# A change to a kernel

A Trainium2 kernel in raw Bass. Each change is traced through the code before it is run; then its result is given, and at the end why.

## The inputs

From the reference program:

~~~python
D_MODEL = 1024
BATCH = 1
SEQ = 1024
DEPTH = 1
DEC_BATCH = 8
DEC_SEQ = 1
PAST_LEN = 2048
PAGE_SIZE = 128
H_A = 4
HD_A = 64
G_B = 4
CHUNK_B = 128
W_B = 256
H_C = 4
HD_C = 64
DILATED_PAIRS = ((128, 1), (512, 4), (2048, 16))
WINDOW_C = 2048
N_BUCKETS = 32
MAX_DIST = 2048
POOL_WINDOWS = (2, 4, 8, 16)
G_D = 4
C_D = 64
POOL_BUF = 15
N_BRANCH = 4
MIX_W = 256
Q_BLOCK = 128
D_IN = 3 * H_A * HD_A + H_A + 2 * W_B + 3 * H_C * HD_C + G_D * C_D
N_EXPERTS = 16
N_GROUPS = 4
TOP_K = 2
D_EXPERT = 256
ALPHA = (2 * DEPTH) ** 0.25
BETA = (8 * DEPTH) ** -0.25
LN_EPS = 1e-5
NEG_INF = -1e30
kernel_name = 'hybrid_fox_gmlp_dilated_pool_moe_step'
~~~

The reference program's inputs, by name, type and shape:

~~~text
x_prompt: float32 [1, 1024, 1024]
x_sample: float32 [8, 1, 1024]
cache_k_a: float32 [1, 160, 128, 4, 64]
cache_v_a: float32 [1, 160, 128, 4, 64]
cache_logf_a: float32 [1, 160, 128, 4]
state_k_c: float32 [1, 8, 2048, 4, 64]
state_v_c: float32 [1, 8, 2048, 4, 64]
state_pool_d: float32 [1, 8, 15, 256]
page_table: int32 [8, 16]
w_in: float32 [1, 1024, 2308]
b_forget: float32 [1, 4]
sgu_ln_g: float32 [1, 256]
sgu_ln_b: float32 [1, 256]
w_spatial: float32 [1, 4, 128, 128]
b_spatial: float32 [1, 4, 128]
t5_table: float32 [32, 4]
w_pool: float32 [1, 4, 64, 64]
pool_scale: float32 [1, 256]
w_gate: float32 [1, 1024, 4096]
b_gate: float32 [1, 4, 1024]
w_branch: float32 [1, 4, 256, 1024]
w_out: float32 [1, 1024, 1024]
ln1_g: float32 [1, 1024]
ln1_b: float32 [1, 1024]
w_router: float32 [1024, 16]
b_router: float32 [16]
w1: float32 [1, 16, 1024, 256]
w3: float32 [1, 16, 1024, 256]
w2: float32 [1, 16, 256, 1024]
ln2_g: float32 [1, 1024]
ln2_b: float32 [1, 1024]
~~~

## The kernel

This version passes the check below. Parts that the changes do not touch are left out, as marked.

~~~python
import math
from contextlib import ExitStack
import numpy as np
import concourse.bass as bass
from concourse import mybir
F32 = mybir.dt.float32
F32R = mybir.dt.float32r
I32 = mybir.dt.int32
U32 = mybir.dt.uint32
ALU = mybir.AluOpType
ACT = mybir.ActivationFunctionType
AX = mybir.AxisListType
P = 128
D = 1024
KD = D // P
SEQ = 1024
NT = SEQ // P
NB = 8
# ... lines 19 to 22 left out
H = 4
HD = 64
W = 256
NE = 16
# ... lines 27 to 31 left out
SCALE = HD ** -0.5
# ... lines 33 to 49 left out
def build(nc, a):
    ctx = ExitStack()
    with ctx:
# ... lines 53 to 58 left out
        GOES_ON = {
# ... lines 60 to 64 left out
            "vc3": ("qd0", 128), "os": ("softplus", 2), "x2": ("v_done", 1), "vo": ("lpre", 1), "heads": ("ltot", 1),
        }
        def S(name):
            name = GOES_ON.get(name, (name, 0))[0]
            if name not in sems:
                sems[name] = ctx.enter_context(nc.semaphore(name))
            return sems[name]
        def N(name, count):
            return GOES_ON[name][1] + count
# ... lines 74 to 77 left out
        VR = QK + 16384
        PD = VR + 8192
        BI = PD + 8192
# ... lines 81 to 88 left out
        va = at(VR, [P, NT, W])
        vp = at(VR, [P, NT, 512])
        fb = at(BI, [P, H, SEQ])
# ... lines 92 to 98 left out
        ident = at(o, [P, P]); o += 512
# ... lines 100 to 108 left out
        lf = at(o, [P, NT + 1, H]); o += 144
        lpre = at(o, [P, NT, H]); o += 128
# ... lines 111 to 118 left out
        lgb = at(o, [P, 32]); o += 128
# ... lines 120 to 125 left out
        lfs = at(o, [P, 2, NB, 16, H]); o += 4096
        qb = at(o, [P, 2, W]); o += 2048
        pA, pC = at(o, [P, NB * 17 * H + 32]), at(o + 2304, [P, NB * 4 * H + 32]); o += 2304 + 640
        sA = pA[:, 0:NB * 17 * H].rearrange("p (b r h) -> p b r h", b=NB, h=H)
# ... lines 130 to 137 left out
        mx = at(o, [P, P]); o += 512
        mcol = at(o, [P, 1]); o += 32
        mrow = at(o, [P, 32]); o += 128
        dsum = at(o, [P, 32]); o += 128
        drec = at(o, [P, 32]); o += 128
        ltot = at(o, [P, 32]); o += 128
        trisA = at(o, [P, P]); o += 512
        ones = at(o, [P, P]); o += 512
        tri_neg = at(o, [P, P]); o += 512
        ones_neg = at(o, [P, P]); o += 512
# ... lines 148 to 154 left out
        def pT_of(br, hh):
            return pT_even if hh == 0 else vp[:, :, W:2 * W] if br else pT_odd
# ... lines 157 to 165 left out
        ps = ctx.enter_context(nc.psum_tensor("ps", [P, 8, 512], F32))
        def pj_index(chunk, t):
            return PROJECTED.index((chunk, t))
        VFA_DONE = pj_index("vfa", NT - 1) + 1
        W_FREE = {2: 9, 3: VFA_DONE, 4: 27}
        PAIRS = [(j, hp) for j in range(NT // 2) for hp in range(H // 2)]
        UNITS = [(2 * j + a_, hp) for j, hp in PAIRS for a_ in range(2)]
        WIDE = [sum(qt >= 4 for qt, _ in UNITS[:u]) for u in range(2 * len(PAIRS) + 1)]
# ... lines 174 to 183 stand in the diff
        oH, oL = at(QK, [P, 4, 2, TOK], F32R), at(OT, [P, 4, 2, TOK], F32R)
        wg, wL = at(BI + 4608, [P, 2, WM + 1]), at(BI + 4608, [P, 2, WM + 1], F32R)
        wH = [at(PSB, [P, WM], F32R), at(RING + TOKB, [P, WM], F32R)]
        assert BI + 4608 + 8 * (WM + 1) <= TMP and 8 * WM // 2 + 512 <= 8192
        sg = at(BI + 256, [P, 2, CH])
        prod = at(BI + 256 + 8 * CH, [P, CH])
        WORDER = RORDER
        BATCHES = ((0, 4), (4, 7), (7, 9))
# ... lines 192 to 226 left out
        for nm, shape, dt in (("before", [P, P], F32), ("ones2", [P, P], F32), ("valid", [P, 9], F32), ("tileno", [P, OVER], F32),
                              ("brow", [P, 16], F32), ("first", [P, 16], F32), ("base", [P, 16], F32), ("token", [P, 9], F32)):
# ... lines 229 to 244 left out
        for nm, shape, dt in (("gsc", [P, 9, 4], F32), ("gin", [P, 9, 4], F32), ("gsum", [P, 9], F32), ("grec", [P, 9], F32), ("g0", [P, 9], F32), ("top", [P, 9], F32),
# ... lines 246 to 264 left out
        def emit_sp2(sp):
            def merge_weights(first, last):
                with sp.Fori(first // 2, last // 2) as i:
# ... lines 268 to 277 left out
            sp.dma_start(ln1[0][:], a["ln1_g"].to_broadcast([P, D])).then_inc(S("wo"), 16)
            sp.dma_start(ln1[1][:], a["ln1_b"].to_broadcast([P, D])).then_inc(S("wo"), 16)
            merge_weights(26, 32)
            for nm in ("before", "valid", "tileno", "first", "base", "token"):
                sp.dma_start(rt[nm][:], a[nm]).then_inc(S("rc"), 16)
            sp.dma_start(rt["brow"][:], a["b_router"].to_broadcast([P, NE])).then_inc(S("rc"), 16)
# ... lines 284 to 306 left out
            def load_w13(m, src):
                half = m % 2
# ... lines 309 to 365 left out
            sp.dma_start(ln2[:, 0, :], a["ln2_g"].to_broadcast([P, D])).then_inc(S("ln2"), 16)
            sp.dma_start(ln2[:, 1, :], a["ln2_b"].to_broadcast([P, D])).then_inc(S("ln2"), 16)
# ... lines 368 to 384 left out
        def emit_pe2(pe, mm, tr):
# ... lines 386 to 446 left out
            def positions(b):
# ... lines 448 to 452 left out
                mm(ps[:, 6 + b % 2, 384:384 + w], rt["ones2"][:], m_, start=True, stop=True).then_inc(S("pos"), 1)
# ... lines 454 to 471 left out
            def x_transposes(q):
                u = q % 2
                pe.wait_ge(S(f"xg{u}"), 16 * (q // 2 + 1))
                for half in range(2):
                    if q >= 1:
                        pe.wait_ge(S("xl"), N("xl", 2 * (q - 1) + half + 1))
# ... lines 478 to 480 left out
            def hidden(q):
# ... lines 482 to 484 left out
                for half in range(2):
                    j = (2 * q + half) % 3
                    pe.wait_ge(S("xl"), N("xl", 2 * q + half + 1))
                    pe.wait_ge(S("w13l"), N("w13l", 2 * q + half + 1))
# ... lines 489 to 522 left out
        def emit_act2(act):
# ... lines 524 to 536 left out
            def merged_high(s):
# ... lines 538 to 541 left out
                act.copy(mring[:, s % 3, :, 0:r], mT[:, :, t * P:t * P + r]).then_inc(S("mhi"), 1)
# ... lines 543 to 545 left out
            for k in range(KD):
                act.wait_ge(S(f"wo1_{k // 4}"), 16)
                act.copy(wo_hi[1][:, k, :], wo_raw[1][:, k, :]).then_inc(S("wo1h"), 1)
# ... lines 549 to 586 left out
            def rows_high(q):
# ... lines 588 to 590 left out
                for half in range(2):
                    act.wait_ge(S("xtr"), N("xtr", 2 * q + half + 1))
# ... lines 593 to 599 left out
            def h_evict(q):
# ... lines 601 to 603 left out
                act.copy(hT[:, q % 2].rearrange("p f r -> p (f r)"), ps[:, 6 + q % 2, 0:2 * P]).then_inc(S("hT"), 1)
# ... lines 605 to 644 left out
        def emit_dve2(dve, link, last_norm):
            dve.sem_inc(S("mp"), 2)
# ... lines 647 to 652 left out
            def split_out_weights(k, done):
# ... lines 654 to 657 left out
                dve.tensor_tensor(lo, raw, hi.bitcast(F32), ALU.subtract).then_inc(S("wo0s"), 1)
            def merge_weight(i, n, u, last):
# ... lines 660 to 675 left out
                dve.sem_inc(S("merge_free"), 1)
# ... lines 677 to 695 left out
            dve.sem_inc(S("merged"), 1)
            def merged_low(s):
# ... lines 698 to 701 left out
                dve.tensor_tensor(mL[:, :, t * P:t * P + r], m, mring[:, s % 3, :, 0:r].bitcast(F32), ALU.subtract).then_inc(S("mlo"), 1)
# ... lines 703 to 711 left out
            dve.sem_inc(S("zeroed"), 1)
# ... lines 713 to 718 left out
            def normed(s):
# ... lines 720 to 727 left out
                dve.sem_inc(S("z"), 1)
# ... lines 729 to 753 left out
            def choose(b):
# ... lines 755 to 773 left out
                dve.tensor_tensor(cho4, cho4, R["gin"][:, sl].rearrange("p t g -> p (t g)").rearrange("p (n o) -> p n o", o=1)
                                  .to_broadcast([P, 4 * n, 4]), ALU.mult).then_inc(S("mask"), 1)
                dve.wait_ge(S("mask"), b + 1)
                link(dve.tensor_tensor(R["tmp"][:, sl], R["chosen"][:, sl], per_expert(R["first"][:], n), ALU.mult))
                link(dve.tensor_reduce(R["top"][:, sl], R["tmp"][:, sl], AX.X, ALU.max))
# ... lines 779 to 790 left out
                link(dve.tensor_copy(acc[:, sl, D + 2], R["top"][:, sl]))
            def place(b):
# ... lines 793 to 796 left out
                total = ps[:, 6 + b % 2, 384:384 + NE * n].rearrange("p (t e) -> p t e", e=NE)
# ... lines 798 to 804 left out
                dve.sem_inc(S("near"), 1)
# ... lines 806 to 811 left out
            def overflow():
# ... lines 813 to 829 left out
                dve.sem_inc(S("routed"), 1)
            def far_slots():
# ... lines 832 to 841 left out
                dve.sem_inc(S("far"), 1)
# ... lines 843 to 854 left out
            def w13_low(m):
                dve.wait_ge(S("w13h"), N("w13h", m + 1))
                raw, lo, hi = (w[:].rearrange("p k n -> p (k n)") for w in (w13_raw[m % 4], w13_lo[m % 3], w13_hi[m % 3]))
                dve.tensor_tensor(lo, raw, hi.bitcast(F32), ALU.subtract).then_inc(S("w13l"), 1)
            def rows_low(q):
# ... lines 860 to 863 left out
                first = float(NE - e) if e < NE else rt["first_e"][:, e - NE:e - NE + 1]
# ... lines 865 to 868 left out
                for half in range(2):
                    dve.wait_ge(S("xh"), N("xh", 2 * q + half + 1))
                    dve.tensor_tensor(xT_lo[u][:, 4 * half:4 * half + 4, :].rearrange("p k r -> p (k r)"),
                                      ps[:, 4 + half, :],
                                      xT_hi[u][:, 4 * half:4 * half + 4, :].bitcast(F32).rearrange("p k r -> p (k r)"), ALU.subtract).then_inc(S("xl"), 1)
# ... lines 874 to 947 left out
        def _(sp):
            sp.dma_start(ident[:], a["ident"]).then_inc(S("ident"), 16)
# ... lines 950 to 965 left out
            sp.dma_start(bfb[:], a["b_forget"].to_broadcast([P, H])).then_inc(S("cst"), 16)
            sp.dma_start(tri_neg[:], a["tri_neg"]).then_inc(S("cst"), 16)
            sp.dma_start(trisA[:], a["tri_after"]).then_inc(S("cst"), 16)
            sp.dma_start(causal[:], a["causal"]).then_inc(S("cst"), 16)
            sp.dma_start(gbB[:, 0, :], a["sgu_ln_g"].to_broadcast([P, W])).then_inc(S("cst"), 16)
            sp.dma_start(gbB[:, 1, :], a["sgu_ln_b"].to_broadcast([P, W])).then_inc(S("cst"), 16)
# ... lines 972 to 974 left out
            sp.dma_start(swb[0:NB, 0, :], a["w_spatial_00"].to_broadcast([NB, 4])).then_inc(S("cst"), 16)
            sp.dma_start(swb[0:NB, 1, :], a["b_spatial_0"].to_broadcast([NB, 4])).then_inc(S("cst"), 16)
# ... lines 977 to 1008 left out
            sp.dma_start(a["v_a_p"].rearrange("(t p) w -> p t w", p=P), va[:]).then_inc(S("out_va"), 16)
            sp.wait_ge(S("lf"), 1)
            sp.dma_start(a["lf_p"].rearrange("(t p) h -> p t h", p=P), lf[:, 0:NT, :]).then_inc(S("out_lf"), 16)
            sp.dma_start(a["lf_s"], lf[0:NB, NT, :]).then_inc(S("out_lf"), 16)
            sp.wait_ge(S("out_lf"), 32)
            sp.dma_start(lgb[:], a["lf_s"].rearrange("b h -> (b h)").rearrange("(o n) -> o n", o=1)
                         .to_broadcast([P, 32])).then_inc(S("lgb"), 16)
# ... lines 1016 to 1019 left out
            sp.wait_ge(S("pt_free1"), 16)
# ... lines 1021 to 1029 left out
            sample_out("qkc", [("k_c_s", 1028)])
            self_scores(1, sC[0:1, :, 3, :])
            store_nat("qkc", W, "k_c_p", None)
# ... lines 1033 to 1041 left out
        def _(pe):
            mm = nc.tensor.matmul
            def tr(out, in_, n=P):
                return nc.tensor.transpose(out, in_, ident[0:n, 0:n])
            def project(chunk, t):
# ... lines 1047 to 1055 left out
                for k in range(KD):
                    if t == NT:
                        for g in range(4):
                            c = slice(g * cw // 4, (g + 1) * cw // 4)
                            m = mm(ps[32 * g:32 * g + NB, j % 2, 0:cw // 4], xT[:, k, SEQ:TOK], w_ring[:, n % 2, k, c],
                                   start=(k == 0), stop=(k == KD - 1))
                    else:
                        m = mm(ps[:, j % 2, 0:cw], xT[:, k, t * P:(t + 1) * P], w_ring[:, n % 2, k, 0:cw],
# ... lines 1064 to 1069 left out
            for h in range(H):
                for q in range(3):
# ... lines 1072 to 1074 left out
                    mm(ps[:, 6 + n % 2, 0:384], t5[:, h:h + 1].to_broadcast([NBUCK + 1, P]), oh_rev[:, q * 384:(q + 1) * 384],
                       start=True, stop=True).then_inc(S("tb_mm"), 1)
            pe.wait_ge(S("tb_src"), 12)
            for i in range(4):
                m = mm(ps[:, 6, i * H:(i + 1) * H], oh_dec[:, i, :], t5[:], start=True, stop=True)
# ... lines 1080 to 1084 left out
            for g in range(4):
                if g >= 2:
                    pe.wait_ge(S("ob"), g - 1)
                elif g == 0:
                    pe.wait_ge(S("tb_src"), 13)
                mm(ps[:, 6 + g % 2, :].rearrange("p (t c) -> p t c", t=NT), wsp[:, g, :],
                   uv[:, 0:NT, W + 64 * g:W + 64 * g + 64], start=True, stop=True).then_inc(S("band_mm"), 1)
            pe.wait_ge(S("ob"), 5)
            for t in range(NT + 1):
# ... lines 1094 to 1096 left out
                for f in range(2):
                    m = tr(ps[:, 4 + t % 2, f * P:f * P + r], uv[0:r, t, f * P:(f + 1) * P], r)
                m.then_inc(S("ob_tr"), 1)
            def qk_transposes(chunk, t, base):
# ... lines 1101 to 1104 left out
                elif chunk == "qka":
                    pe.wait_ge(S("obT"), NT + 1)
                else:
                    pe.wait_ge(S("pt_free0"), 32)
                    pe.wait_ge(S("pt_free1"), 16)
                for f in range(4):
                    m = tr(ps[:, 4 + t % 2, f * P:(f + 1) * P], nat[:, t % 2, f * P:(f + 1) * P])
                m.then_inc(S(f"qk_tr_{chunk}"), 1)
            for t in TILE_ORDER[1:]:
                project("vfa", t)
            for i, t in enumerate(TILE_ORDER):
                if i:
                    project("qka", t)
                if i >= 2:
                    qk_transposes("qka", TILE_ORDER[i - 1], 0)
            qk_transposes("qka", 7, 0)
# ... lines 1121 to 1140 stand in the diff
                    qt, hp = UNITS[u]
                    L = P * (qt + 1)
                    if u:
                        pe.wait_ge(S("sc_free"), 32 * br + (2 * u if qt >= 4 else 2 * (u - 1)))
                    for c in range(0, L, 512):
                        e = min(L, c + 512)
                        for hh in range(2):
                            lo = 64 * hh
                            bank = 2 * hh + (c // 512 if qt >= 4 else u % 2)
                            m = mm(ps[:, bank, 0:e - c], qT[lo:lo + 64, hp, qt * P:(qt + 1) * P], kT[lo:lo + 64, hp, c:e],
# ... lines 1151 to 1153 left out
                    if br == 0:
                        for hh in range(2):
                            bank = 2 * hh + ((L - 1) // 512 if qt >= 4 else u % 2)
                            w = (L - P) % 512
                            mm(ps[:, bank, w:w + P], ident[:], causal[:], start=False, stop=True).then_inc(S("sc"), 1)
                def transposes(u, hh):
                    qt, hp = UNITS[u]
                    n = 2 * u + hh
                    pe.wait_ge(S("ex"), 32 * br + n + 1)
                    for c in range(1 + (qt >= 4)):
                        pe.wait_ge(S(f"pt_free{c}"), 32 * br + n if c == 0 else 16 * br + 2 * WIDE[u] + hh)
                        for k in range(4 * c, min(qt + 1, 4 * c + 4)):
                            m = tr(ps[:, 4 + c, (k % 4) * P:(k % 4 + 1) * P], pbuf[br][n % 4][:, k * P:(k + 1) * P])
                        m.then_inc(S(f"pt{c}"), 1)
                def values(i):
                    j, hp = PAIRS[i]
                    pe.wait_ge(S("rec"), 8 * br + i + 1)
                    pe.wait_ge(S("on"), 8 * br + i)
                    for a_ in range(2):
                        for hh in range(2):
                            col = 4 * (i % 2) + 2 * a_ + hh
                            mm(ps[64 * hh:64 * hh + 64, 7, a_ * P:(a_ + 1) * P], arec[:, col:col + 1].to_broadcast([P, 64]), ident[:],
# ... lines 1176 to 1178 left out
                    if j >= 2:
                        pe.wait_ge(S("pt_free1"), 16 * br + 2 * WIDE[2 * i + 2])
                    for k in range(2 * j + 2):
                        lo = 0 if k <= 2 * j else P
                        for hh in range(2):
                            m = mm(ps[64 * hh:64 * hh + 64, 6, lo:2 * P], v_of(k, 2 * hp + hh), pT_of(br, hh)[:, k, lo:2 * P],
                                   start=(k == 0), stop=(k == 2 * j + 1))
                    m.then_inc(S("pv"), 1)
# ... lines 1187 to 1191 left out
                    if u % 2 == 0 and u:
                        values(u // 2 - 1)
                    transposes(u, 0)
                    transposes(u, 1)
                tail()
                values(7)
            def bias_a():
# ... lines 1199 to 1209 stand in the diff
            def spread(br):
                pe.wait_ge(S("dmc"), br + 1)
                mm(ps[:, 6, P:P + 32], mcol[0:32, 0:1].to_broadcast([32, P]), ident[0:32, 0:32],
                   start=True, stop=True).then_inc(S("dmb"), 1)
            def total(br):
                pe.wait_ge(S("dsum"), br + 1)
                mm(ps[:, 6, 2 * P:2 * P + 32], ones[:], dsum[:], start=True, stop=True).then_inc(S("dtot"), 1)
            def values_a(s):
                b, half = s // 2, s % 2
                pe.wait_ge(S("dp"), 1)
                pe.wait_ge(S(f"vdma{s % 2}"), VD_A[s])
                if half == 0 and b >= 2:
                    pe.wait_ge(S("vo"), N("vo", b - 1))
                nr = 8 + half
                for r in range(nr):
                    a_, g = half * 8 + r, r % 4
                    w = (b * 17 + a_) * H
                    m = mm(ps[32 * g:32 * g + 32, 2 + b % 2, 0:W], pA[:, w:w + 32], kv[:, half, r, :],
                           start=(a_ < 4), stop=(a_ >= 13))
                m.then_inc(S("dv"), 1)
            def values_of_c(b, bank):
                pe.wait_ge(S("dp"), 2)
# ... lines 1232 to 1234 left out
                for r in range(4):
                    w = (b * 4 + r) * H
                    m = mm(ps[32 * r:32 * r + 32, bank, W:2 * W], pC[:, w:w + 32], values_c(b)[:, r, :], start=True, stop=True)
                m.then_inc(S("dv"), 1)
            def heads_out(br, bank):
                pe.wait_ge(S("vo"), N("vo", NB * (br + 1)))
                for b in range(NB):
                    for f in range(2):
# ... lines 1243 to 1259 stand in the diff
                if i >= 2:
                    qk_transposes("qkc", TILE_ORDER[i - 1], 0)
                decode_slot(i)
            qk_transposes("qkc", 7, 0)
            for i, t in enumerate(TILE_ORDER):
                project("vpd", t)
                decode_slot(9 + i)
            pe.wait_ge(S("bands"), 80)
            pe.wait_ge(S("evicted"), 45)
            for g in range(4):
# ... lines 1270 to 1273 left out
                mm(pg[:, 1:NT, :], bands[:, g, 1, :], vp[:, 1:NT, col], start=True, stop=False)
                mm(pg[:, 1:NT, :], bands[:, g, 2, :], vp[:, 0:NT - 1, col], start=False, stop=True)
                mm(pg[:, 0, :], bands[:, g, 0, :], vp[:, 0, col], start=True, stop=True).then_inc(S("band_mm"), 1)
            heads_out(0, 6)
            pe.wait_ge(S("dn"), 5)
            for t in range(NT + 1):
# ... lines 1280 to 1285 left out
                for f in range(2):
                    m = tr(ps[:, 4 + t % 2, f * P:f * P + r], src[:, f * P:(f + 1) * P], r)
                m.then_inc(S("d_tr"), 1)
            pe.wait_ge(S("dT"), NT + 1)
            for f in range(2):
                for c in range(3):
# ... lines 1292 to 1294 left out
                    mm(ps[:, n % 2, 0:CH], wpb[:, f, :], dT[:, f, c * CH:(c + 1) * CH],
# ... lines 1296 to 1305 left out
            attention(1, bias_c, lambda k, h: vp[:, k, h * 64:h * 64 + 64], side_c, lambda: None)
            emit_pe2(pe, mm, tr)
        @block.scalar
        def _(act):
            def evict(chunk, t):
# ... lines 1311 to 1314 left out
                if t == NT:
                    q = CHUNKS[chunk][1] // 4
                    if chunk == "vfa":
                        act.wait_ge(S("cleared"), 2)
                        act.copy(fa[0:NB, NT, :], ps[96:96 + NB, j % 2, q - H:q])
                    for g in range(4):
# ... lines 1321 to 1323 left out
                        else:
                            m = act.copy(s_nat[0:NB, SC[chunk] + g * q:SC[chunk] + (g + 1) * q], src)
# ... lines 1326 to 1331 left out
                if chunk in ("qka", "qkc"):
                    if i >= 3:
                        act.wait_ge(S(f"qk_tr_{chunk}"), i - 2)
                        act.wait_ge(S(f"st{t % 2}"), 16 * (t // 2 + 4 * (chunk == "qkc")))
                    elif chunk == "qkc":
                        act.wait_ge(S(f"st{t % 2}"), 16 * 4)
                    act.copy(nat[:, t % 2, :], src).then_inc(S("evicted"), 1)
                elif chunk == "vfa":
# ... lines 1340 to 1342 left out
                    act.copy(va[:, t, :], src[:, 0:W])
                    act.copy(fa[:, t, :], src[:, W:W + H]).then_inc(S("evicted"), 1)
                else:
                    if i == 1:
                        act.wait_ge(S("pv"), 8)
                        act.wait_ge(S("out_va"), 16)
                    act.copy(vp[:, t, :], src).then_inc(S("evicted"), 1)
# ... lines 1350 to 1353 left out
            for n in range(12):
                h, q = n // 3, n % 3
                act.wait_ge(S("tb_mm"), n + 1)
                act.copy(tb_src[:, h, q * 384:(q + 1) * 384], ps[:, 6 + n % 2, 0:384]).then_inc(S("tb_src"), 1)
            act.wait_ge(S("tb_mm"), 13)
            act.copy(bC[:].rearrange("p s h -> p (s h)"), ps[:, 6, 0:16]).then_inc(S("tb_src"), 1)
# ... lines 1360 to 1364 left out
            act.activation(fae[:], faz[:], ACT.Exp, scale=-1.0).then_inc(S("softplus"), 1)
# ... lines 1366 to 1369 left out
            def values_out(b):
                act.wait_ge(S("dv"), 2 * b + 2)
                act.copy(vo[:, b, :], ps[:, 2 + b % 2, 0:W]).then_inc(S("vo"), 1)
            def attention(br):
                def weights(u, hh):
                    qt, hp = UNITS[u]
                    n = 2 * u + hh
                    p_ = pbuf[br][n % 4][:, 0:P * (qt + 1)]
                    act.wait_ge(S("sc_free"), 32 * br + n + 1)
                    act.activation(p_, p_, ACT.Exp, scale=-1.0, bias=am[:, n % 8:n % 8 + 1],
                                   accum_out=asum[:, n % 8:n % 8 + 1]).then_inc(S("ex"), 1)
                def blocks(u, hh):
                    qt, hp = UNITS[u]
                    nb = min(4, qt + 1)
                    act.wait_ge(S("pt0"), 32 * br + 2 * u + hh + 1)
                    if u >= 2 and u % 2 == 0:
# ... lines 1386 to 1411 stand in the diff
                values_ready(9 + i)
            for n in range(6):
                f, c = n // 3, n % 3
                act.wait_ge(S("po_mm"), n + 1)
                act.activation(oT[:, 3, f, c * CH:(c + 1) * CH], ps[:, n % 2, 0:CH], ACT.Copy,
                               scale=psc[:, f:f + 1]).then_inc(S("oDn"), 1)
            act.wait_ge(S("oDn"), 6)
            act.sem_inc(S("oD"), 1)
            attention(1)
            emit_act2(act)
        @block.vector
        def _(dve):
            n_chain = [0]
            def link(ins):
                n_chain[0] += 1
                ins.then_inc(S("dve_chain"), 1)
                dve.wait_ge(S("dve_chain"), n_chain[0])
            link(dve.memset(t5[NBUCK:NBUCK + 1, :], 1.0))
            dve.sem_inc(S("cleared"), 1)
            link(dve.memset(fa[:], 0.0))
            dve.sem_inc(S("cleared"), 1)
            dve.memset(ones[:], 1.0)
            dve.memset(ones_neg[:], -1.0)
            dve.memset(mx[:], 0.0)
# ... lines 1436 to 1438 left out
            dve.sem_inc(S("cleared"), 1)
# ... lines 1440 to 1443 left out
            dve.sem_inc(S("idx"), 1)
# ... lines 1445 to 1455 left out
            link(dve.reciprocal(rs[:], rs[:]))
            for t in range(NT + 1):
                r = rows(t)
                v = uv[0:r, t, W:2 * W]
                link(dve.tensor_scalar(v, v, mv[0:r, t, 0:1], rs[0:r, t:t + 1], ALU.subtract, ALU.mult))
                link(dve.tensor_tensor(v, v, gbB[0:r, 0, :], ALU.mult))
                link(dve.tensor_tensor(v, v, gbB[0:r, 1, :], ALU.add))
            dve.sem_inc(S("v_done"), 1)
            for g in range(4):
                dve.wait_ge(S("band_mm"), g + 1)
                u = uv[:, 0:NT, 64 * g:64 * g + 64]
                dve.scalar_tensor_tensor(u, ps[:, 6 + g % 2, :].rearrange("p (t c) -> p t c", t=NT),
                                         bsp[:, g:g + 1], u, ALU.add, ALU.mult).then_inc(S("ob"), 1)
# ... lines 1469 to 1471 left out
            dve.tensor_tensor(uv[0:NB, NT, 0:W], uv[0:NB, NT, 0:W], st_s[0:NB, :], ALU.mult).then_inc(S("ob"), 1)
# ... lines 1473 to 1481 left out
            link(dve.memset(sA[:, :, 16, :], NEG))
            def self_score(br, lo):
                link(dve.tensor_tensor(sd[0:NB, :], s_nat[0:NB, lo:lo + W], s_nat[0:NB, lo + W:lo + 2 * W], ALU.mult))
                link(dve.tensor_reduce(selfs[0:NB, br, :], sd[0:NB, :].rearrange("p (h d) -> p h d", h=H), AX.X, ALU.add))
                dve.sem_inc(S("self"), 1)
            dve.wait_ge(S("evicted"), pj_index("qka", NT) + 1)
            self_score(0, 0)
            link(dve.tensor_reduce(sel[:], ident[:].rearrange("p (g j) -> p j g", g=4)[:, 0:H, :], AX.X, ALU.add))
            dve.wait_ge(S("lfg"), 16 * NB)
            link(dve.memset(lfs[:, :, :, 15, :], 0.0))
            link(dve.tensor_copy(lfs[:, 0, :, 0:15, :], lfg[:, :, 1:16, :]))
            cur = 0
            for d in (1, 2, 4, 8):
                dve.tensor_copy(lfs[:, 1 - cur, :, 16 - d:16, :], lfs[:, cur, :, 16 - d:16, :])
                link(dve.tensor_tensor(lfs[:, 1 - cur, :, 0:16 - d, :], lfs[:, cur, :, 0:16 - d, :],
                                       lfs[:, cur, :, d:16, :], ALU.add))
                cur = 1 - cur
            assert cur == 0
            dve.tensor_tensor(ltot[:].rearrange("p (b h) -> p b h", b=NB), lfs[:, 0, :, 0, :], lfg[:, :, 0, :],
                              ALU.add).then_inc(S("ltot"), 1)
            def key_sums(s):
                b, half = s // 2, s % 2
                dve.wait_ge(S("kq"), s + 1)
                dve.tensor_reduce(sA[:, b, half * 8:half * 8 + 8, :], kq[half][:].rearrange("p r (h d) -> p r h d", h=H),
                                  AX.X, ALU.add).then_inc(S("ks"), 1)
            def key_sums_c(b):
                dve.wait_ge(S("kq"), 16 + b + 1)
                dve.tensor_reduce(sC[:, b, 0:3, :], kc[:, b % 2].rearrange("p r (h d) -> p r h d", h=H),
                                  AX.X, ALU.add).then_inc(S("ks"), 1)
            for i in range(5):
                key_sums(i)
            def qk_evict(chunk, first=1, last=8):
                for i in range(first, last + 1):
                    t = TILE_ORDER[i]
                    dve.wait_ge(S(f"qk_tr_{chunk}"), i)
                    if i == 1 and chunk == "qka":
                        dve.wait_ge(S("out_vb"), 16)
                    src = ps[:, 4 + t % 2, :].rearrange("p (f r) -> p f r", f=4)
                    dve.tensor_scalar(qT[:, :, t * P:(t + 1) * P], src[:, 0:2, :], SCALE, None, ALU.mult)
                    link(dve.tensor_copy(kT[:, :, t * P:(t + 1) * P], src[:, 2:4, :]))
                    dve.sem_inc(S(f"qkT_{chunk}"), 1)
            dve.wait_ge(S("evicted"), VFA_DONE)
            fz = fa[:].rearrange("p t h -> p t h")
            link(dve.tensor_tensor(fz, fz, bfb[:].rearrange("p (o h) -> p o h", o=1).to_broadcast([P, NT + 1, H]), ALU.add))
# ... lines 1526 to 1528 left out
            link(dve.scalar_tensor_tensor(lf[:], fa[:], 0.0, fal[:], ALU.min, ALU.subtract))
            dve.sem_inc(S("lf"), 1)
            link(dve.memset(lpre[:, 0, :], 0.0))
            for t in range(1, NT):
                link(dve.tensor_tensor(lpre[:, t, :], lpre[:, t - 1, :], lf[:, t - 1, :], ALU.add))
            dve.sem_inc(S("lpre"), 1)
            key_sums(5)
            key_sums(6)
# ... lines 1537 to 1545 stand in the diff
                    for hh in range(2):
                        src = ps[64 * hh:64 * hh + 64, bank, 384 + 16 * f:400 + 16 * f].rearrange("p (b h) -> p b h", h=2)[:, :, hh]
                        m = dve.tensor_copy(oT[64 * hh:64 * hh + 64, 2 * br, f, SEQ:TOK], src)
                link(m)
                dve.sem_inc(S("so"), 1)
            def attention(br, bias_of, side):
                def shifted(u, hh):
                    qt, hp = UNITS[u]
                    L = P * (qt + 1)
                    n = 2 * u + hh
                    dve.wait_ge(S("sc"), 32 * br + n + 1)
                    if n >= 4:
                        dve.wait_ge(S("pt0" if UNITS[u - 2][0] < 4 else "pt1"),
                                    32 * br + n - 3 if UNITS[u - 2][0] < 4 else 16 * br + 2 * WIDE[u - 2] + hh + 1)
                    elif br and n == 2:
                        for x in range(2):
                            dve.wait_ge(S(f"st{x}"), 16 * NT)
                        dve.wait_ge(S("sd_vpd"), 16)
                        dve.wait_ge(S("out"), 16 * 5)
                    bank = 2 * hh if qt >= 4 else 2 * hh + u % 2
                    src = ps[:, bank:bank + 1 + (qt >= 4), :].rearrange("p a b -> p (a b)")[:, 0:L]
                    dve.tensor_tensor_reduce(out=pbuf[br][n % 4][:, 0:L], in0=src, in1=bias_of(2 * hp + hh, qt), scale=-1.0,
                                             scalar=3.0e38, op0=ALU.add, op1=ALU.min,
                                             accum_out=am[:, n % 8:n % 8 + 1]).then_inc(S("sc_free"), 1)
                def blocks(u, hh):
# ... lines 1571 to 1579 stand in the diff
                    col = 4 * (i % 2)
                    dve.reciprocal(arec[:, col:col + 4], asum[:, col:col + 4]).then_inc(S("rec"), 1)
# ... lines 1582 to 1588 stand in the diff
                            decode_out(1, 7)
                    to = oT[:, 2 * br, hp, j * 2 * P:(j + 1) * 2 * P]
                    link(dve.tensor_copy(to, ps[:, 7, 0:2 * P]))
                    dve.tensor_tensor(to, ps[:, 6, 0:2 * P], to, ALU.mult).then_inc(S("on"), 1)
                shifted(0, 0)
                shifted(0, 1)
                for u in range(16):
                    if u and u % 2 == 0:
                        inverse_sums(u // 2 - 1)
                    if u < 15:
                        shifted(u + 1, 0)
                        shifted(u + 1, 1)
                    if br and u == 14:
                        dve.wait_ge(S("sc_free"), 64)
# ... lines 1603 to 1633 stand in the diff
                mxv = mx[:, 0:32].rearrange("p (b h) -> p b h", b=NB)
                dve.tensor_reduce(mxv, v, AX.X, ALU.max).then_inc(S("dmx"), 1)
                dve.wait_ge(S("dmx_tr"), br + 1)
                dve.tensor_reduce(mcol[0:32, :], ps[0:32, 6, 0:P], AX.X, ALU.max).then_inc(S("dmc"), 1)
                dve.wait_ge(S("dmb"), br + 1)
                link(dve.tensor_copy(mrow[:], ps[:, 6, P:P + 32]))
                mb = mrow[:].rearrange("p (b o h) -> p b o h", b=NB, o=1).to_broadcast([P, NB, n, H])
                dve.tensor_tensor(s[:], s[:], mb, ALU.subtract).then_inc(S("dsh"), 1)
                dve.wait_ge(S("dex"), br + 1)
                dve.tensor_reduce(dsum[:].rearrange("p (b h) -> p b h", b=NB), v, AX.X, ALU.add).then_inc(S("dsum"), 1)
                before_total()
                dve.wait_ge(S("dtot"), br + 1)
                link(dve.reciprocal(drec[:], ps[:, 6, 2 * P:2 * P + 32]))
# ... lines 1647 to 1653 stand in the diff
            qk_evict("qkc", 3, 3)
            for i in range(4, 9):
                qk_evict("qkc", i, i)
                key_sums_c(i - 2)
            key_sums_c(7)
            dve.wait_ge(S("ks"), 24)
            dve.wait_ge(S("selfd1"), N("selfd1", 16))
            link(dve.tensor_scalar(sC[:], sC[:], SCALE, None, ALU.mult))
            link(dve.tensor_tensor(sC[:], sC[:], bC[:].rearrange("p (o r) h -> p o r h", o=1).to_broadcast([P, NB, 4, H]), ALU.add))
            decode_softmax(1, sC, lambda: None, lambda: None)
            dve.wait_ge(S("spool"), 32)
            for g, w in enumerate(WINDOWS):
                v = spool[0:NB, 16 - w:16, 64 * g:64 * g + 64].rearrange("p w c -> p c w")
                link(dve.tensor_reduce(sd[0:NB, 64 * g:64 * g + 64], v, AX.X, ALU.add))
                link(dve.scalar_tensor_tensor(sd[0:NB, 64 * g:64 * g + 64], sd[0:NB, 64 * g:64 * g + 64], 1.0 / w,
                                              spool[0:NB, 15, 64 * g:64 * g + 64], ALU.mult, ALU.subtract))
# ... lines 1670 to 1674 left out
            dve.sem_inc(S("dn"), 1)
            to_oT(None, "d_tr", "dT")
            decode_out(0, 6)
            last_norm = attention(1, lambda h, qt: tb[:, h, SEQ - P - P * qt:SEQ], lambda u: None)
            emit_dve2(dve, link, last_norm)
        @block.gpsimd
        def _(pool):
# ... lines 1682 to 1686 left out
            def load_keys(s):
                b, half = s // 2, s % 2
                gather(kv[:, half, 0:8, :].rearrange("p r w -> p (r w)"), a["cache_k"], idx[:, b, half:half + 1], f"kdma{half}")
            def load_values(s):
                b, half = s // 2, s % 2
                gather(kv[:, half, 0:8, :].rearrange("p r w -> p (r w)"), a["cache_v"], idx[:, b, half:half + 1], f"vdma{half}")
                if half:
# ... lines 1694 to 1702 left out
            def load_q(n, b, lo):
                if n >= 2:
                    pool.wait_ge(S("kq"), 2 * (n - 1) if n <= NB + 1 else 16 + n - 1 - NB)
                pool.dma_start(qb[:, n % 2, :], a["s_dram"][b:b + 1, lo:lo + W].to_broadcast([P, W])
                               ).then_inc(S(f"qd{n % 2}"), 16)
            def times_q(out, k, r, n):
                q = qb[:, n % 2, :].rearrange("p (o w) -> p o w", o=1).to_broadcast([P, r, W])
# ... lines 1710 to 1715 left out
            for s in range(16):
                b, half = s // 2, s % 2
                if half == 0 and b + 1 < NB:
                    load_q(b + 1, b + 1, 0)
                pool.wait_ge(S(f"qd{b % 2}"), 16 * (b // 2 + 1))
                pool.wait_ge(S(f"kdma{half}"), 16 * (b + 1))
                if s >= 2:
                    pool.wait_ge(S("ks"), s - 1)
                times_q(kq[half][:], kv[:, half, 0:8, :], 8, b)
# ... lines 1725 to 1732 left out
            def key_step_c(b):
                if b + 1 < NB:
                    load_q(NB + b + 1, b + 1, SC["qkc"])
# ... lines 1736 to 1738 left out
            pool.wait_ge(S("pv"), 8)
# ... lines 1740 to 1742 left out
            load_q(NB, 0, SC["qkc"])
            key_step_c(0)
            key_step_c(1)
            for s in range(2, 16):
                pool.wait_ge(S("dv"), s - 1)
                load_values(s)
                if s < NB:
                    pool.wait_ge(S("ks"), 16 + s - 1)
# ... lines 1751 to 1753 left out
            def split_x(k, n):
                pool.tensor_copy(xH[:, k, :], xT[:, k, :]).then_inc(S("x2"), 1)
                pool.wait_ge(S("x2"), N("x2", 2 * n + 1))
                pool.tensor_tensor(xL[:, k, :], xT[:, k, :], xH[:, k, :].bitcast(F32), ALU.subtract).then_inc(S("x2"), 1)
# ... lines 1758 to 1772 left out
            pool.wait_ge(S("pv"), 16)
# ... lines 1774 to 1868 left out
~~~

## The check

Each version is built for the chip and then run in the instruction-level simulator with its race detector on. The run must end, and the outputs must be finite and agree with the reference within bounds. A version can fail by a data race, a semaphore race, a deadlock, NaN or inf, wrong values, a read of memory that it has not written, or a refusal by the build. The simulator fills memory that was never written with NaN and refuses most reads of bytes that still belong to an earlier tile.

## Change 1, to the kernel above

~~~diff
--- before.py
+++ after.py
@@ -174,10 +174,9 @@
         VD_A = [16 * (b + 1) * (1 + half) for b in range(NB) for half in range(2)]
         def values_c(b):
             return kv[:, b // 2 % 2, 4 * (b % 2):4 * (b % 2) + 4, :]
-        SLOTS_A = {i: ["top", "spread", "total"][i:i + 1] if i < 3 else [i - 3] for i in range(18)}
+        SLOTS_A = {i: [i] if i < 16 else [] for i in range(18)}
         for i, step in enumerate(("top_c", "spread_c", "total_c")):
-            SLOTS_A[13 + i].append(step)
-        SLOTS_A[17].append(15)
+            SLOTS_A[11 + i].append(step)
         VALUES_C = {1: (0, 1), 2: (2, 3), 4: (4, 5), 5: (6, 7)}
         HEADS_C = 6
         xH, xL = at(RING, [P, KD, TOK], F32R), at(XT, [P, KD, TOK], F32R)
@@ -1121,20 +1120,18 @@
             pe.wait_ge(S("lf"), 1)
             pe.wait_ge(S("lpre"), 1)
             n = 0
+            pe.wait_ge(S("ob"), 5)
             for h in range(H):
                 for half in range(2):
                     if n >= 2:
                         pe.wait_ge(S("fb"), n - 1)
-                    elif n == 0:
-                        pe.wait_ge(S("ob"), 5)
                     for q in range(4):
-                        t = half * 4 + q
-                        o_ = ps[:, 6 + n % 2, q * P:(q + 1) * P]
-                        mm(o_, lf[:, t, h:h + 1].to_broadcast([P, P]), tri_neg[:], start=True, stop=(t == 0))
-                        if t:
-                            m = mm(o_, lpre[:, t, h:h + 1].to_broadcast([P, P]), ones_neg[:], start=False, stop=True)
+                        m = mm(ps[:, 6 + n % 2, q * P:(q + 1) * P], lf[:, half * 4 + q, h:h + 1].to_broadcast([P, P]), tri_neg[:],
+                               start=True, stop=True)
                     m.then_inc(S("fb_mm"), 1)
                     n += 1
+                    if n == 2:
+                        mm(ps[:, 3, 0:32], ones_neg[:], lpre[:].rearrange("p t h -> p (t h)"), start=True, stop=True).then_inc(S("fb_mm"), 1)
             def attention(br, bias_ready, v_of, side, tail):
                 pt_used = [32 * br, 16 * br]
                 def scores(u):
@@ -1199,11 +1196,24 @@
                 pe.wait_ge(S("fb"), 8)
                 pe.wait_ge(S("evicted"), 27)
                 pe.wait_ge(S("qkT_qka"), 8)
+                pe.wait_ge(S("ltot"), 1)
+                mm(ps[:, 5, 0:32], trisA[:], ltot[:], start=True, stop=True).then_inc(S("lsuf"), 1)
             def tail_a():
                 pe.wait_ge(S("sc_free"), 32)
                 project("qkc", NT)
                 project("qkc", 0)
-            attention(0, bias_a, lambda k, h: va[:, k, h * 64:h * 64 + 64], lambda i: None, tail_a)
+            def side_a(i):
+                if i == 2:
+                    pe.wait_ge(S("dmx"), 1)
+                    tr(ps[:, 7, W:W + P], mx[:]).then_inc(S("dmx_tr"), 1)
+                elif i == 3:
+                    pe.wait_ge(S("dmc"), 1)
+                    mm(ps[:, 7, W:W + 32], mcol[0:32, 0:1].to_broadcast([32, P]), ident[0:32, 0:32],
+                       start=True, stop=True).then_inc(S("dmb"), 1)
+                elif i == 5:
+                    pe.wait_ge(S("dsum"), 1)
+                    mm(ps[:, 7, W:W + 32], ones[:], dsum[:], start=True, stop=True).then_inc(S("dtot"), 1)
+            attention(0, bias_a, lambda k, h: va[:, k, h * 64:h * 64 + 64], side_a, tail_a)
             def top(br):
                 pe.wait_ge(S("dmx"), br + 1)
                 tr(ps[:, 6, 0:P], mx[:]).then_inc(S("dmx_tr"), 1)
@@ -1243,17 +1253,13 @@
                         m = mm(ps[:, bank, 384 + 2 * (NB * f + b):386 + 2 * (NB * f + b)], vo[:, b, f * P:(f + 1) * P], sel[:, 2 * f:2 * f + 2],
                                start=True, stop=True)
                 m.then_inc(S("heads"), 1)
-            steps = {"top": lambda: top(0), "spread": lambda: spread(0), "total": lambda: total(0),
-                     "top_c": lambda: top(1), "spread_c": lambda: spread(1), "total_c": lambda: total(1)}
+            steps = {"top_c": lambda: top(1), "spread_c": lambda: spread(1), "total_c": lambda: total(1)}
             def decode_slot(i):
                 for step in SLOTS_A[i]:
                     if step in steps:
                         steps[step]()
                     else:
                         values_a(step)
-            pe.wait_ge(S("ltot"), 1)
-            pe.wait_ge(S("on"), 8)
-            mm(ps[:, 6, 0:32], trisA[:], ltot[:], start=True, stop=True).then_inc(S("lsuf"), 1)
             for i, t in enumerate(TILE_ORDER):
                 if i >= 2:
                     project("qkc", t)
@@ -1386,26 +1392,38 @@
                         act.wait_ge(S("pv"), 8 * br + u // 2)
                     act.copy(pT_of(br, hh)[:, 0:nb, u % 2 * P:u % 2 * P + P],
                              ps[:, 4, 0:nb * P].rearrange("p (k r) -> p k r", r=P)).then_inc(S("pt_free0"), 1)
+                def high_blocks(u, hh):
+                    qt, hp = UNITS[u]
+                    if qt >= 4:
+                        act.wait_ge(S("pt1"), 16 * br + 2 * WIDE[u] + hh + 1)
+                        act.copy(pT_of(br, hh)[:, 4:qt + 1, P:2 * P],
+                                 ps[:, 5, 0:(qt - 3) * P].rearrange("p (k r) -> p k r", r=P)).then_inc(S("pt_free1"), 1)
                 weights(0, 0)
                 weights(0, 1)
-                for u in range(16):
+                for u in range(0, 16, 2):
+                    weights(u + 1, 0)
+                    weights(u + 1, 1)
+                    blocks(u, 0)
+                    blocks(u, 1)
                     for hh in range(2):
-                        blocks(u, hh)
-                        if u < 15:
-                            weights(u + 1, hh)
+                        blocks(u + 1, hh)
+                        high_blocks(u + 1, hh)
+                    if br == 0 and u == 8:
+                        act.wait_ge(S("dsh"), 1)
+                        act.activation(sA[:], sA[:], ACT.Exp).then_inc(S("dex"), 1)
+                    if u < 14:
+                        weights(u + 2, 0)
+                        weights(u + 2, 1)
             def values_ready(i):
                 for step in SLOTS_A[i]:
                     if step in range(1, 16, 2):
                         values_out(step // 2)
             attention(0)
             for i, t in enumerate(TILE_ORDER):
-                if i == 2:
-                    act.wait_ge(S("dsh"), 1)
-                    act.activation(sA[:], sA[:], ACT.Exp).then_inc(S("dex"), 1)
                 evict("qkc", t)
                 values_ready(i)
             for i, t in enumerate(TILE_ORDER):
-                if i == 6:
+                if i == 4:
                     act.wait_ge(S("dsh"), 2)
                     act.activation(sC[:], sC[:], ACT.Exp).then_inc(S("dex"), 1)
                 evict("vpd", t)
@@ -1537,9 +1555,15 @@
             for i in range(1, 9):
                 qk_evict("qka", i, i)
                 key_sums(6 + i)
+            dve.wait_ge(S("fb_mm"), 3)
+            link(dve.tensor_copy(dsum[:], ps[:, 3, 0:32]))
             for n in range(8):
-                dve.wait_ge(S("fb_mm"), n + 1)
-                dve.tensor_copy(fb[:, n // 2, (n % 2) * 512:(n % 2) * 512 + 512], ps[:, 6 + n % 2, :]).then_inc(S("fb"), 1)
+                if n >= 2:
+                    dve.wait_ge(S("fb_mm"), n + 2)
+                first = dsum[:].rearrange("p (t h) -> p h t", h=H)[:, n // 2, 4 * (n % 2):4 * (n % 2) + 4]
+                dve.tensor_tensor(fb[:, n // 2, (n % 2) * 512:(n % 2) * 512 + 512].rearrange("p (t r) -> p t r", r=P),
+                                  ps[:, 6 + n % 2, :].rearrange("p (t r) -> p t r", r=P),
+                                  first.rearrange("p (t o) -> p t o", o=1).to_broadcast([P, 4, P]), ALU.add).then_inc(S("fb"), 1)
             def decode_out(br, bank):
                 dve.wait_ge(S("heads"), N("heads", br + 1))
                 for f in range(2):
@@ -1571,9 +1595,8 @@
                     qt, hp = UNITS[u]
                     if qt >= 4:
                         dve.wait_ge(S("pt1"), 16 * br + 2 * WIDE[u] + hh + 1)
-                        if u % 2 == 0:
-                            dve.wait_ge(S("pv"), 8 * br + u // 2)
-                        dve.tensor_copy(pT_of(br, hh)[:, 4:qt + 1, u % 2 * P:u % 2 * P + P],
+                        dve.wait_ge(S("pv"), 8 * br + u // 2)
+                        dve.tensor_copy(pT_of(br, hh)[:, 4:qt + 1, 0:P],
                                         ps[:, 5, 0:(qt - 3) * P].rearrange("p (k r) -> p k r", r=P)).then_inc(S("pt_free1"), 1)
                 def inverse_sums(i):
                     dve.wait_ge(S("ex"), 32 * br + 4 * (i + 1))
@@ -1582,7 +1605,9 @@
                 def norm(i):
                     j, hp = PAIRS[i]
                     dve.wait_ge(S("pv"), 8 * br + i + 1)
-                    if br:
+                    if br == 0:
+                        softmax_step(i)
+                    else:
                         for n, b in enumerate(VALUES_C.get(i, ())):
                             dve.tensor_copy(vo[:, b, :], ps[:, 7 - n, W:2 * W]).then_inc(S("vo"), 1)
                         if i == HEADS_C:
@@ -1603,31 +1628,54 @@
                         dve.sem_inc(S("merge_free"), 2)
                     if u and u % 2 == 0:
                         norm(u // 2 - 1)
-                    blocks(u, 0)
-                    blocks(u, 1)
+                    if u % 2 == 0:
+                        blocks(u, 0)
+                        blocks(u, 1)
                     side(u)
                 inverse_sums(7)
                 return lambda: norm(7)
-            def side_a(n):
-                if n == 1:
+            mA = mrow[:].rearrange("p (b o h) -> p b o h", b=NB, o=1).to_broadcast([P, NB, 17, H])
+            rA = drec[:].rearrange("p (b o h) -> p b o h", b=NB, o=1).to_broadcast([P, NB, 17, H])
+            s16 = sA[:, :, 0:16, :]
+            def softmax_step(i):
+                if i == 2:
+                    dve.wait_ge(S("dmx_tr"), 1)
+                    dve.tensor_reduce(mcol[0:32, :], ps[0:32, 7, W:W + P], AX.X, ALU.max).then_inc(S("dmc"), 1)
+                elif i == 3:
+                    dve.wait_ge(S("dmb"), 1)
+                    link(dve.tensor_copy(mrow[:], ps[:, 7, W:W + 32]))
+                    dve.tensor_tensor(sA[:], sA[:], mA, ALU.subtract).then_inc(S("dsh"), 1)
+                elif i == 5:
+                    dve.wait_ge(S("dtot"), 1)
+                    link(dve.reciprocal(drec[:], ps[:, 7, W:W + 32]))
+                    dve.tensor_tensor(sA[:], sA[:], rA, ALU.mult).then_inc(S("dp"), 1)
+            def side_a(u):
+                if u == 0:
+                    dve.wait_ge(S("lgb"), 16)
+                    dve.wait_ge(S("lsuf"), 1)
+                    link(dve.tensor_tensor(ltot[:], ps[:, 5, 0:32], lgb[:], ALU.add))
+                    link(dve.tensor_tensor(lfs[:, 0], lfs[:, 0],
+                                           ltot[:].rearrange("p (b o h) -> p b o h", b=NB, o=1).to_broadcast([P, NB, 16, H]), ALU.add))
+                elif u == 1:
                     key_sums(15)
+                elif u == 2:
+                    dve.wait_ge(S("ks"), 16)
+                    link(dve.scalar_tensor_tensor(s16, s16, SCALE, lfs[:, 0], ALU.mult, ALU.add))
+                elif u == 3:
+                    dve.wait_ge(S("selfd0"), N("selfd0", 16))
+                    link(dve.tensor_scalar(sA[:, :, 16, :], sA[:, :, 16, :], SCALE, None, ALU.mult))
+                    dve.tensor_reduce(mx[:, 0:32].rearrange("p (b h) -> p b h", b=NB), sA[:].rearrange("p b r h -> p b h r"),
+                                      AX.X, ALU.max).then_inc(S("dmx"), 1)
+                elif u == 10:
+                    dve.wait_ge(S("dex"), 1)
+                    dve.tensor_reduce(dsum[:].rearrange("p (b h) -> p b h", b=NB), sA[:].rearrange("p b r h -> p b h r"),
+                                      AX.X, ALU.add).then_inc(S("dsum"), 1)
             attention(0, lambda h, qt: fb[:, h, 0:P * (qt + 1)], side_a)()
             link(dve.memset(sC[:, :, 3, :], 0.0))
             dve.wait_ge(S("evicted"), pj_index("qkc", NT) + 1)
             self_score(1, SC["qkc"])
             link(dve.memset(wpb[:], 0.0))
             dve.sem_inc(S("wpb0"), 1)
-            dve.wait_ge(S("lgb"), 16)
-            dve.wait_ge(S("lsuf"), 1)
-            link(dve.tensor_tensor(ltot[:], ps[:, 6, 0:32], lgb[:], ALU.add))
-            dve.sem_inc(S("ba"), 1)
-            link(dve.tensor_tensor(lfs[:, 0], lfs[:, 0],
-                                   ltot[:].rearrange("p (b o h) -> p b o h", b=NB, o=1).to_broadcast([P, NB, 16, H]), ALU.add))
-            dve.wait_ge(S("ks"), 16)
-            dve.wait_ge(S("selfd0"), N("selfd0", 16))
-            s16 = sA[:, :, 0:16, :]
-            link(dve.scalar_tensor_tensor(s16, s16, SCALE, lfs[:, 0], ALU.mult, ALU.add))
-            link(dve.tensor_scalar(sA[:, :, 16, :], sA[:, :, 16, :], SCALE, None, ALU.mult))
             def decode_softmax(br, s, before_total, between):
                 n = s.shape[2]
                 v = s[:].rearrange("p b r h -> p b h r")
@@ -1647,7 +1695,7 @@
                 between()
                 rb = drec[:].rearrange("p (b o h) -> p b o h", b=NB, o=1).to_broadcast([P, NB, n, H])
                 dve.tensor_tensor(s[:], s[:], rb, ALU.mult).then_inc(S("dp"), 1)
-            decode_softmax(0, sA, lambda: qk_evict("qkc", 1, 1), lambda: None)
+            qk_evict("qkc", 1, 1)
             qk_evict("qkc", 2, 2)
             key_sums_c(0)
             key_sums_c(1)
~~~

### Trace

1. Hunks in order.
 - `SLOTS_A` becomes one value step per slot, with `top_c/spread_c/total_c` in 11, 12, 13.
 - The PE forget bias drops the per-tile `lpre` matmul and gains one into bank 3, columns 0:32, counted on `fb_mm`.
 - `lsuf` moves into `bias_a`, bank 5. PE `side_a` puts softmax matmuls in bank 7, columns 256 up. The `on >= 8` wait and the old slots go.
 - ACT gets `high_blocks` for odd units, a new order of `weights`, and both moved `Exp` calls.
 - DVE adds `dsum` to the bias, copies only even high blocks, and runs `softmax_step` and `side_a` inside attention. `S("ba")` loses its increment.

2. Bias counts. PE increments `fb_mm` at n=0 (1), n=1 (2), the extra matmul (3), n=2 (4), up to n=7 (9). DVE waits for 3, copies bank 3 into `dsum`, adds n=0 and n=1, then waits n+2: 4 at n=2, 9 at n=7. PE at n=2 waits `fb >= 1`, after the extra matmul is queued, so no cycle forms. Bank 3 is next written by `scores(1)`, behind `fb >= 8`. Closed.

3. Bias values. The old term was minus the partition sum of `lpre[:, t, h]`, the same in every row. `ones_neg.T @ lpre` gives that in column `t*4+h`. The view `"p (t h) -> p h t"` indexed `[n // 2, 4*(n%2):...+4]` picks head n//2, tiles 0..3 or 4..7. The four `tri_neg` matmuls in a bank are single start/stop groups on disjoint columns, so clearing has_written bits loses no sum. `ob >= 5` still precedes the first write.

4. `lsuf` in bank 5. `qkT_qka >= 8` means DVE has drained banks 4 and 5. `ltot >= 1` is incremented before attention. Could the first wide transpose overwrite it? That is unit 8, whose `pt_free1` wait is 0. It also waits `ex >= 17`, hence `sc_free >= 17` from `shifted(8,0)` in DVE trip 7, long after the linked read in `side(0)`. Closed by `ex`.

5. `pt_free1` now has two incrementing engines. Unit 8: DVE raises it to 1, 2. `high_blocks(9,0)` waits `pt1 >= 3`, and PE produces that only after `pt_free1 >= 2`. ACT raises it to 3, 4. DVE for unit 10 waits `pt1 >= 5`, produced after `pt_free1 >= 4`. Unit 15 ends at 16. The increments are strictly chained, so no wait can be met by a different one.

6. Data of `high_blocks`. Unit 9 has qt=5: destination 4:6, columns 128:256, source 256 columns. Even unit 8 writes 4:5, columns 0:128. The overwrite guard for odd units is ACT's own earlier `pv >= 8*br + u//2` in `blocks(u)`. `values(4)` waits `pt_free1 >= 4`.

7. Progress of the new ACT order. Trip 0: `weights(1)` needs `shifted(1)`, which DVE runs in trip 0 from `scores(1)`; the printed scores waits permit it, while the loop head placing it is left out. In trip 2, `weights(3)` needs `shifted(3)`, which waits for unit 1's transposes, and of ACT these need `weights(1)`, `blocks(0)` and `blocks(1,0)`. In trip 8, ACT does `weights(9)`, blocks, high blocks, then waits `dsh >= 1`. DVE in trip 8 runs `inverse_sums(3)` (ex 16, units 0..7), `shifted(9)`, `norm(3)`, and needs nothing of unit 10. In trip 14, `u + 1` is 15 and no further weights follow.

8. Softmax handshake.
 - `mx` is reduced in DVE `side(3)`; `values(2)` is PE trip 6, and `norm(2)` takes `dmx_tr` and gives `dmc`.
 - `values(3)` spreads in trip 8; `norm(3)` gives `dsh`, ACT gives `dex`, and DVE `side(10)` sums.
 - `values(5)` in trip 12 totals, and `norm(5)` gives `dp`.
 
 Each producer precedes its consumer in this chain, some within the same trip. The call of `side(i)` is in left-out lines; branch 1's `norm(i)` reads its side results right after `pv >= 8*br + i + 1`, which is consistent with a call before the `pv` increment.

9. Bank 7. Does a side matmul collide with a DVE read? `values(i)` waits `on >= i`, and `on` rides the last instruction of `norm(i-1)`, behind the step's bank 7 read. The Trainium skill says VectorE is strict FIFO. The read in `norm(i)` waits its own `dmx_tr`, `dmb` or `dtot` and the pair's `pv`. The next bank 7 writes wait `on >= i+1`. Closed.

10. `side_a` waits. `lgb` follows `lf` on SP before its printed `pt_free1 >= 16` wait. `ks >= 16` counts 5+2+8 plus `key_sums(15)` in `side(1)`. `selfd0` now blocks trip 3: if its DMA stood behind SP's `pt_free1 >= 16`, this would hang. The call of `self_scores(0, ...)` is left out; the printed score for branch 1 is behind that wait, and `self` for branch 0 is raised before attention. No printed line makes the cycle.

11. The removed `on >= 8`. The next bank 6 writer is now `top(1)` in slot 11, behind `dmx >= 2`, which DVE raises after `norm(7)`. Banks 2 and 3 are freed by `sc_free >= 32` in `tail_a`. `values_a(0)` waits `dp` and `vdma0`. `values_a(4)` needs `vo` of b=0 and 1 at most; `values_a(3)` raised `dv` to 4 in slot 3, where ACT copies b=1.

12. Branch C slots. PE `top_c`, `spread_c`, `total_c` fall at vpd trips 2, 3, 4. ACT waits `dsh >= 2` at trip 4, before evicting it; `dmb` came at trip 3, so `dsh` is reachable, then `dex` frees `dsum` for `total_c`. DVE needs `key_sums_c(7)` first, whose pool step needs `dv >= 6`, slot 5, and `ks >= 22`, which `key_sums_c(5)` raises earlier on DVE. Closed.

13. Operands and leftovers. All PSUM operands stay on PE, ACT and DVE, fp32, one PSUM input each. `sA`, `mA` and `rA` all have shape [128, 8, 17, 4]. `dsum` is rewritten at trip 10, after the `fb` adds. No printed line waits on `ba`; part of `GOES_ON` is left out, so nothing is concluded.

14. Weighing. No fault is established. The riskiest new access is the ACT read of bank 5 with the shared `pt_free1`; the wait `pt1 >= 16*br + 2*WIDE[u] + hh + 1` closes it. What remains is the left-out place of `selfd0` on SP and any left-out user of `ba`. The forecast is a pass.

Verdict before the run: it passes the check (chance of passing: 80 in 100).

### Result

The version passed the check. It also gave the right result on a Trainium2 chip.

## Why change 1 passed

A near version failed with a data race:

~~~text
PsumBankConflict: PSUM bank conflict (core 0): DVE READ(ps) and the earlier PE WRITE(ps) both use PSUM bank 5, partitions 0-31, and nothing orders them: the earlier instruction is PE instruction #368 and engine DVE is only synchronized with PE instructions through #358.
Prior Instruction I-2203 :  PE Matmult wait:S[ltot]>=1 out=[dt.float32@ps_set+2560:[[4096, 128], [1, 32]]] in=[dt.float32@b57_96832_105_set:[[32, 128], [1, 32]], dt.float32@b58_96960_106_set:[[128, 128], [1, 128]]] start_tensor_calc=True stop_tensor_calc=True tile_size=(128, 128) tile_position=(0, 0)  update:S[lsuf]++1
[cut]
~~~

From that version to this one:

~~~diff
--- before.py
+++ after.py
@@ -1133,6 +1133,4 @@
                     if n == 2:
                         mm(ps[:, 3, 0:32], ones_neg[:], lpre[:].rearrange("p t h -> p (t h)"), start=True, stop=True).then_inc(S("fb_mm"), 1)
-                        pe.wait_ge(S("ltot"), 1)
-                        mm(ps[:, 5, 0:32], trisA[:], ltot[:], start=True, stop=True).then_inc(S("lsuf"), 1)
             def attention(br, bias_ready, v_of, side, tail):
                 pt_used = [32 * br, 16 * br]
@@ -1199,4 +1197,6 @@
                 pe.wait_ge(S("evicted"), 27)
                 pe.wait_ge(S("qkT_qka"), 8)
+                pe.wait_ge(S("ltot"), 1)
+                mm(ps[:, 5, 0:32], trisA[:], ltot[:], start=True, stop=True).then_inc(S("lsuf"), 1)
             def tail_a():
                 pe.wait_ge(S("sc_free"), 32)
~~~

The tightest place is the `lsuf` matmul into bank 5, columns 0:32. The last `qk_transposes("qka", 7, 0)` also uses bank 5 (`ps[:, 4 + t % 2, ...]`, 7 % 2 = 1), and DVE drains it in `qk_evict("qka", i, i)`.

In this version the matmul stands in `bias_a`, after `pe.wait_ge(S("qkT_qka"), 8)`. `qk_evict` raises that semaphore once per tile, after a linked copy, so 8 means that the reads of all eight tiles are complete.

The near version issued it in the forget-bias loop, under `if n == 2:`. Only `ltot` was waited on there, and DVE raises `ltot` before any `qk_evict`. The `fb` wait did not help, because `n` becomes 2 at the end of the second pass and `pe.wait_ge(S("fb"), n - 1)` comes only on the next one. The message shows this matmul, with `wait:S[ltot]>=1` and `update:S[lsuf]++1`, against a DVE read of bank 5 that is synchronized with PE only through #358. That read is likely the eviction of tile 7.

The message applies the bank rule. The Trainium skill's page on PSUM says the same: two engines on one bank and quadrant must be ordered, whatever the columns.

After the matmul, the linked `ltot` read in `side(0)` precedes the `ex` value 17 that unit 8's first wide transpose needs.

The trace in hindsight. Step 4 decided it: it closed the new bank 5 write with `qkT_qka >= 8`, the wait whose absence breaks the near version, and also covered the later overwrite through `ex`.

Step 14 ranked a different bank 5 access as the riskiest, the ACT read in `high_blocks`; the near run points to the `lsuf` write.

Steps 7, 8, 10 and 13 rested partly on left-out lines: the PE loop head, the call of `side(i)`, the SP place of `self_scores(0, ...)`, and users of `ba`. Step 12 also did, since the call of `key_step_c(7)` is not printed. The pass settles that none of these deadlocks this version.

To carry over. When a matmul is moved earlier into a PSUM bank that another engine still drains, check that PE has waited for the completion of the last read of that bank, even when the columns differ or the operand is ready.
